# A change to a kernel

A Trainium2 kernel in raw Bass. Each change is traced through the code before it is run; then its result is given, and at the end why.

## The inputs

From the reference program:

~~~python
D_MODEL = 1024
BATCH = 1
SEQ = 256
DEPTH = 1
DEC_BATCH = 8
DEC_SEQ = 1
PAST_LEN = 2048
PAGE_SIZE = 128
N_HEADS = 8
HEAD_DIM = 64
ATTN_WIDTH = N_HEADS * HEAD_DIM
CONV_CH = D_MODEL // 2
CONV_WIDTH = 31
MOBA_BLOCK = 256
MOBA_TOPK = 3
Q_CHUNK = 16
D_FF = ((8 * D_MODEL // 3 + 255) // 256) * 256
EPS = 1e-6
NEG = -1e30
kernel_name = 'moba_conformer_hybrid_step'
_drawn_inputs = setup_inputs
def setup_inputs(seed: int = 0) -> dict:
    key = jax.random.key(seed)
    ks = jax.random.split(key, 24)
    f32 = jnp.float32
    n_pages = PAST_LEN // PAGE_SIZE
    n_used = DEC_BATCH * n_pages
    n_phys = n_used + max(1, n_used // 4)
    nrm = lambda k, shape, s: jax.random.normal(k, shape, f32) * s
    page_table = jax.random.permutation(ks[0], n_phys)[:n_used].reshape(DEC_BATCH, n_pages).astype(jnp.int32)
    w_in_cols = 3 * ATTN_WIDTH + 2 * CONV_CH + 2 * D_MODEL
    return {
        'x_prompt': nrm(ks[1], (BATCH, SEQ, D_MODEL), 1.0),
        'x_sample': nrm(ks[2], (DEC_BATCH, DEC_SEQ, D_MODEL), 1.0),
        'cache_k': nrm(ks[3], (n_phys, PAGE_SIZE, N_HEADS, HEAD_DIM), 1.0),
        'cache_v': nrm(ks[4], (n_phys, PAGE_SIZE, N_HEADS, HEAD_DIM), 1.0),
        'state_conv': nrm(ks[5], (DEC_BATCH, CONV_WIDTH - 1, CONV_CH), 0.5),
        'page_table': page_table,
        'c_prompt': nrm(ks[6], (BATCH, D_MODEL), 1.0),
        'c_sample': nrm(ks[7], (DEC_BATCH, D_MODEL), 1.0),
        'w_ada': nrm(ks[8], (D_MODEL, 6 * D_MODEL), 0.5 * D_MODEL ** -0.5),
        'b_ada': nrm(ks[9], (6 * D_MODEL,), 0.01),
        'g_norm1': 1.0 + nrm(ks[10], (D_MODEL,), 0.02),
        'w_in': nrm(ks[11], (D_MODEL, w_in_cols), D_MODEL ** -0.5),
        'g_q': 1.0 + nrm(ks[12], (HEAD_DIM,), 0.02),
        'g_k': 1.0 + nrm(ks[13], (HEAD_DIM,), 0.02),
        'w_attn_proj': nrm(ks[14], (ATTN_WIDTH, D_MODEL), ATTN_WIDTH ** -0.5),
        'w_dwconv': nrm(ks[15], (CONV_WIDTH, 1, CONV_CH), CONV_WIDTH ** -0.5),
        'b_dwconv': nrm(ks[16], (CONV_CH,), 0.01),
        'g_conv_ln': 1.0 + nrm(ks[17], (CONV_CH,), 0.02),
        'b_conv_ln': nrm(ks[18], (CONV_CH,), 0.01),
        'w_conv_proj': nrm(ks[19], (CONV_CH, D_MODEL), CONV_CH ** -0.5),
        'w_out': nrm(ks[20], (D_MODEL, D_MODEL), D_MODEL ** -0.5),
        'g_norm2': 1.0 + nrm(ks[21], (D_MODEL,), 0.02),
        'w_ffn_in': nrm(ks[22], (D_MODEL, 2 * D_FF), D_MODEL ** -0.5),
        'w_ffn_out': nrm(ks[23], (D_FF, D_MODEL), D_FF ** -0.5),
    }
def setup_inputs(seed=0):
    import zlib
    import numpy as np
    out = dict(_drawn_inputs(seed))
    spreads = {}
    factors = {'b_ada': 2.866,
     'g_norm1': 2.821,
     'g_q': 18.507,
     'g_k': 7.813,
     'b_dwconv': 8.0,
     'g_conv_ln': 23.495,
     'b_conv_ln': 48.583,
     'g_norm2': 8.0}
    for name, (base, spread) in spreads.items():
        noise = np.random.default_rng([zlib.crc32(name.encode()), seed]).standard_normal(out[name].shape)
        drawn = base * np.exp(spread * noise) if base else spread * noise
        out[name] = __import__('jax').numpy.asarray(drawn.astype(out[name].dtype))
    for name, factor in factors.items():
        out[name] = (out[name] * factor).astype(out[name].dtype)
    return out
~~~

## The kernel

This version passes the check below. Parts that the changes do not touch are left out, as marked.

~~~python
from contextlib import ExitStack
import concourse.bass as bass
from concourse import mybir
F32 = mybir.dt.float32
F32R = mybir.dt.float32r
I32 = mybir.dt.int32
U32 = mybir.dt.uint32
ALU = mybir.AluOpType
ACT = mybir.ActivationFunctionType
AX = mybir.AxisListType
P = 128
D = 1024
KD = D // P
S = 256
B = 8
# ... lines 16 to 36 left out
FAR = 1e33
SLOT = 4096
RING = 3
K_RING = 3
V_ADA, V_G1, V_G2, V_BDW, V_GLN, V_BLN, V_GQ, V_GK, V_ROWS = 0, 48, 56, 64, 68, 72, 76, 77, 78
# ... lines 42 to 48 stand in the diff
         + [(f"o{t}", f"out{t // 4}", t % 4, 0, KD) for t in range(8)]
         + [(f"f{4 * n + e}", f"fin{n}", (0, 2, 1, 3)[e], 0, KD) for n in range(FT // 2) for e in range(4)]
         + [(f"y{t}", f"fout{t}", 0, k, min(k + 8, FT)) for t in range(KD) for k in range(0, FT, 8)])
UNIT_RING = 4
AHEAD = UNIT_RING - 1
FIRST_OUT, FIRST_FFN = 2 * KD, 3 * KD
LAST_UNIT = {slot: u for u, (_, slot, _, _, _) in enumerate(UNITS)}
ADA_AFTER = {3: 4, 9: 5, 13: 6, FIRST_OUT + 1: 7, FIRST_OUT + 3: 8, FIRST_OUT + 5: 9}
ADT_AFTER = {5: 4, 11: 5, 15: 6, FIRST_OUT + 2: 7, FIRST_OUT + 4: 8, FIRST_OUT + 6: 9, FIRST_FFN + 5: 10, FIRST_FFN + 9: 11}
TOGETHER = 3
PLACE = dict(zip(SLOTS, [0, 1, 2, 0, 1, 2, 0, 1] + [n % 2 for n in range(B - 1)]))
PLACE.update(conv=2, attn=1, mod4=0, mod5=0, out0=3, mod6=2, out1=4, mod7=0, mod8=2, mod9=0, mod10=3, mod11=4)
PLACE.update({name: (1, 2, 0)[n % 3] for n, name in enumerate(x for x in SLOTS if x[0] == "f")})
BEFORE = {name: next((x for x in reversed(SLOTS[:n]) if PLACE[x] == PLACE[name]), None) for n, name in enumerate(SLOTS)}
LOADS = {name: sum(1 for x in SLOTS[:n + 1] if PLACE[x] == PLACE[name]) for n, name in enumerate(SLOTS)}
FILLS = (["c"] + [f"x{t}" for t in range(8)] + ["vec", "st0", "st1", "adt"]
         + [f"{x}{t}" for x in "qkv" for t in range(4)] + ["a0", "b0", "vn0", "vn1", "vs", "ks", "kn0", "kn1", "so", "a1", "b1"])
for _b in range(B - 1):
    FILLS.append(f"g{FIRST_GATE[_b]}")
    if _b == B - 2:
        FILLS += ["ct", "lnm"]
    FILLS.append(f"g{FIRST_GATE[_b] + 1}")
    FILLS.append(THIRD.get(_b, "lnv"))
# ... lines 72 to 83 stand in the diff
NUMBER = {name: n for n, name in enumerate(FILLS)}
SPLITS = ([("q", t, f"q{t}") for t in range(1, 4)] + [(x, t, f"{x}{t}") for x in "kv" for t in range(4)]
          + [("glu", 0, "a0"), ("glu", 2, "b0"), ("glu", 1, "a1"), ("glu", 3, "b1")])
SPLIT = {name: n for n, (_, _, name) in enumerate(SPLITS)}
ON_POOL = tuple(name for _, _, name in SPLITS if name != "q2")
ON_DVE = tuple(name for _, _, name in SPLITS if name not in ON_POOL)
# ... lines 90 to 96 stand in the diff
CONV_LOOPS = 6
CONV_PART = CT * (TAPS - 1) // CONV_LOOPS
CONV_SPLIT = (6, 6, 8)
def program(nc, x_prompt, x_sample, cache_k, cache_v, state_conv, page_table, c_prompt, c_sample,
            w_ada, b_ada, g_norm1, w_in, g_q, g_k, w_attn_proj, w_dwconv, b_dwconv,
            g_conv_ln, b_conv_ln, w_conv_proj, w_out, g_norm2, w_ffn_in, w_ffn_out,
            y_prompt, y_sample, k_prompt, v_prompt, conv_prompt, k_sample, v_sample, conv_sample):
    with ExitStack() as ctx:
# ... lines 105 to 110 left out
        def sem(name):
            return ctx.enter_context(nc.semaphore(name))
# ... lines 113 to 123 left out
        ident = sb("ident", [P, P])
# ... lines 125 to 136 left out
        vec = vt[:, 0:V_ROWS]
        taps = vt[:, V_ROWS:].rearrange("p (t c) -> p t c", c=CT)
        modT = sb("modT", [P, 48, B + 1])
        cT = sb("cT", [P, KD, 32])
# ... lines 141 to 147 left out
        mrow = sb("mrow", [P, 2, P])
# ... lines 149 to 152 left out
        cmp1, cmp2 = (mrow[0:H, 0, 64 * e:64 * e + 64].rearrange("p (m n) -> p m n", m=NB) for e in range(2))
# ... lines 154 to 227 left out
        qbc = [pb("qbc0"), pb("qbc1")]
        chain = pb("chain")
        psS = pb("psS")
        psT = pb("psT")
# ... lines 232 to 237 stand in the diff
        spread_max, spread_sum = small[:, 0:H], small[:, 16:16 + H]
        pv, pvT, ownT = chain, psT[:, 384:392], small[:, 256:256 + AT * B]
        vec_in, x_in, c_in, st_in, pt_in = sem("vec_in"), sem("x_in"), sem("c_in"), sem("st_in"), sem("pt_in")
        w_full = [sem(f"w_full{n}") for n in range(RING + 2)]
        k_full = [sem(f"k_full{n}") for n in range(K_RING)]
# ... lines 243 to 248 stand in the diff
        pool_step = sem("pool_step")
        acc_full = sem("acc_full")
        acc_free = [sem("acc_free0"), sem("acc_free1")]
        dve_step = sem("dve_step")
# ... lines 253 to 270 left out
        ps_ready, pb_ready, pe_ready, pn_ready = sem("ps_ready"), sem("pb_ready"), sem("pe_ready"), sem("pn_ready")
# ... lines 272 to 282 left out
        def bank_of(name):
            return qbc[int(name[1]) - 2] if name in ("f2", "f3") else acc[NUMBER[name] % 2]
        def when_full(eng, name):
            eng.wait_ge(acc_full, NUMBER[name] + 1)
            return bank_of(name)
        def freed(ins, name):
            return ins.then_inc(acc_free[NUMBER[name] % 2], 1)
        def wait_freed(eng, name):
            eng.wait_ge(acc_free[NUMBER[name] % 2], NUMBER[name] // 2 + 1)
# ... lines 292 to 294 left out
        def unit(u):
            _, slot, t, k0, k1 = UNITS[u]
            n, kn = PLACE[slot], FT if slot[:4] == "fout" else 4 if slot in ("conv", "attn") else KD
# ... lines 298 to 300 left out
        def unit_place_free(eng, u):
            if u >= UNIT_RING:
# ... lines 303 to 306 left out
                else:
                    eng.wait_ge(acc_full, NUMBER[name] + 1)
# ... lines 309 to 320 left out
        def _(sp):
            def load(name):
                dst = slot_at(name)
                before = BEFORE[name]
                if name == "conv":
                    sp.wait_ge(k_used, STEPS // CH * (CH * B - 1))
                if name == "mod4":
                    sp.wait_ge(v_full[CH - 1], 16 * B)
                if name == "out0":
                    sp.wait_ge(v_used, CH * B)
                if name == "out1":
                    sp.wait_ge(pp_ready, B)
                    sp.wait_ge(ownt_ready, 1)
                if before is not None:
                    if before[:3] == "ada":
# ... lines 336 to 341 stand in the diff
                kind, num = name.rstrip("0123456789"), int(name[len(name.rstrip("0123456789")):] or 0)
                def cols(w, c0, n_):
                    return w[:, c0:c0 + n_].rearrange("(k p) n -> p k n", p=P)
                glu0 = 3 * A
                if kind == "ada":
                    parts = [(dst.rearrange("p (k n) -> p k n", k=2),
                              w_ada[2 * P * num:2 * P * num + 2 * P, 0:2 * D].rearrange("(k p) n -> p k n", p=P))]
                elif kind == "mod":
                    parts = [(full, cols(w_ada, 512 * num, 512))]
                elif kind in ("q", "k", "v"):
                    parts = [(full, cols(w_in, A * "qkv".index(kind), A))]
                elif kind == "glu":
                    parts = [(full[:, :, 0:2 * P], cols(w_in, glu0, 2 * P)),
                             (full[:, :, 2 * P:4 * P], cols(w_in, glu0 + C, 2 * P))]
                elif kind == "mix":
                    wide = P * (3 if THIRD.get(num, "")[:1] == "g" else 2)
                    parts = [(full[:, :, 0:wide], cols(w_in, glu0 + 2 * C + P * FIRST_GATE[num], wide))]
                    if num < 4:
                        parts.append((full[:, :, 2 * P:3 * P], cols(w_in, glu0 + C * (num % 2) + P * (num // 2 + 2), P)))
                elif kind in ("conv", "attn"):
                    w = w_conv_proj if kind == "conv" else w_attn_proj
                    parts = [(dst.rearrange("p (k n) -> p k n", k=4), w.rearrange("(k p) n -> p k n", p=P))]
                elif kind == "out":
                    parts = [(full, cols(w_out, 512 * num, 512))]
                elif kind == "fin":
# ... lines 367 to 374 left out
                for d, s in parts:
                    sp.dma_start(d, s).then_inc(w_full[PLACE[name]], 16)
            load(SLOTS[0])
            for t in range(2):
                sp.dma_start(xn[:, t, :], x_prompt[0, t * P:(t + 1) * P, :]).then_inc(x_in, 16)
            sp.dma_start(xn[0:B, 2, :], x_sample[:, 0, :]).then_inc(x_in, 16)
            sp.dma_start(ptable[:, :], page_table.rearrange("(o b) p -> o (b p)", o=1).to_broadcast([P, B * PG]))\
# ... lines 382 to 384 left out
            for e in range(2):
                for t in range(3):
                    wait_freed(sp, f"y{t}{e}")
                    half = slice(512 * e, 512 * e + 512)
                    dst = y_prompt[0, t * P:(t + 1) * P, half] if t < 2 else y_sample[:, 0, half]
                    sp.dma_start(dst, yn[0:dst.shape[0], t, half]).then_inc(stored, 16)
            sp.wait_ge(stored, 16 * 15)
        @block.gpsimd
        def _(pool):
# ... lines 394 to 399 left out
            step(g.memset(ident[:, :], 0.0))
            g.affine_select(out=ident[:, :], in_=ident[:, :], compare_op=ALU.not_equal, fill=1.0,
# ... lines 402 to 482 left out
            def add_taps(b, part):
                for i in conv_part(b, part):
# ... lines 485 to 488 left out
                    g.tensor_tensor(cvT[:, t, 0:S], cvT[:, t, 0:S], cprod[:, i % CONV_RING, :], ALU.add)\
                        .then_inc(conv_added, 1)
            pool.wait_ge(rows_ready, 1)
            pool.wait_ge(acc_full, NUMBER["vec"] + 1)
# ... lines 493 to 497 left out
            for name in ON_POOL:
# ... lines 499 to 503 left out
                if name == "v0":
                    pool.wait_ge(acc_full, NUMBER[LAST_FILL["k"]] + 1)
# ... lines 506 to 512 left out
            for b in range(B):
                add_taps(b, 0)
                if b == 0:
                    pool.wait_ge(acc_full, NUMBER["b1"] + 1)
# ... lines 517 to 525 left out
        def _(act):
            def func(out, in_, f, **kw):
                return nc.scalar.activation(out, in_, f, **kw)
            act.dma_start(cn[0:1, :], c_prompt).then_inc(c_in, 16)
            act.dma_start(cn[1:B + 1, :], c_sample).then_inc(c_in, 16)
            act.wait_ge(c_in, 32)
            func(cn, cn, ACT.Silu).then_inc(c_silu, 1)
            act.wait_ge(consts, 2)
            bank = when_full(act, "c")
# ... lines 535 to 543 stand in the diff
            for t in range(3):
                rows = slice(0, P if t < 2 else B)
                func(squares[t][rows, :], xn[rows, t, :], ACT.Square, accum_out=rowsq[rows, t:t + 1]).then_inc(row_sq, 1)
            act.wait_ge(row_sq, 3)
            func(rowfac, rowsq, ACT.Sqrt, scale=1.0 / D, bias=eps[:, :]).then_inc(row_root, 1)
            def root(name, n, dst):
                bank = when_full(act, name)
                freed(func(dst, bank[:, 0:R], ACT.Sqrt, scale=1.0 / n, bias=eps[:, :]), name)
            act.dma_start(conv_sample[:, 0:TAPS - 2, :], state_conv[:, 1:TAPS - 1, :]).then_inc(stored, 16)
            bank = when_full(act, "vec")
            freed(func(vt[:, :], bank[:, 0:V_ROWS + TAPS * CT], ACT.Copy), "vec")
            act.wait_ge(ada_used, 4)
            for m in range(2):
                func(firstrows[:, P * m:P * m + P], modbank[m][:, 0:P], ACT.Copy).then_inc(rows_of_mod, 1)
            def raw(name, t):
                bank = when_full(act, f"{name}{t}")
                freed(func(qkvT[:, "qkv".index(name) * 4 + t, :], bank[:, 0:R], ACT.Copy), f"{name}{t}")
# ... lines 561 to 566 left out
            def high(name):
# ... lines 568 to 570 left out
                if SPLIT[name] >= PRE_RING:
                    act.wait_ge(acc_full, NUMBER[SPLITS[SPLIT[name] - PRE_RING][2]] + 1)
                func(part, w, ACT.Copy).then_inc(phi_ready, 1)
            act.wait_ge(gs1_ready, 1)
            for t in range(H_BY_DVE, KD):
                func(hT[:, t, 0:S], hT[:, t, 0:S], ACT.Identity, scale=gs[:, t, 0:1], bias=modT[:, t, 0:1])\
                    .then_inc(h_by_act, 1)
            high("q1")
            for t in range(KD):
# ... lines 580 to 582 left out
                func(hhi[:, t, :], hT[:, t, :], ACT.Copy).then_inc(hhi_ready, 1)
# ... lines 584 to 597 left out
            func(qroot, chain[:, 0:32].rearrange("p (t b) -> p t b", t=4), ACT.Sqrt, scale=1.0 / DH, bias=eps[:, :])\
# ... lines 599 to 605 left out
            func(qsplit[32:32 + B, :], psS[32:32 + B, :], ACT.Copy).then_inc(qs_ready, 1)
            func(qsplit[0:B, :], psS[0:B, :], ACT.Copy).then_inc(qs_ready, 1)
            func(snat, psS[0:B, :].rearrange("p (a n) -> p a n", a=2), ACT.Copy).then_inc(qs_ready, 1)
# ... lines 609 to 671 left out
            def split_weights(u):
                if u < len(UNITS):
# ... lines 674 to 676 left out
                    func(whi[:, place, 0:n, :], w, ACT.Copy).then_inc(whi_ready, 1)
            def conv_rows():
                act.wait_ge(ln_s, 1)
                for t in range(CT):
                    func(cvT[:, t, :], cvT[:, t, :], ACT.Silu, scale=vec[:, V_GLN + t:V_GLN + t + 1],
                         bias=vec[:, V_BLN + t:V_BLN + t + 1]).then_inc(cv_ready, 1)
                act.wait_ge(stored, 16 * 9)
                for t in range(CT):
                    act.wait_ge(cv_ready, t + 1)
                    func(chi[:, t, :], cvT[:, t, :], ACT.Copy).then_inc(rhi_ready, 1)
            def values(b):
                act.wait_ge(v_used, CH * (b + 1))
                func(pvm[:, :], pv[:, :], ACT.Copy).then_inc(pvm_ready, 1)
# ... lines 690 to 693 left out
                for e in range(2):
                    rows = slice(DH * e, DH * e + DH)
                    func(oT[rows, :, S + b], pvT[rows, e:H:2], ACT.Copy).then_inc(o_ready, 1)
            for b in range(B):
# ... lines 698 to 707 left out
                act.wait_ge(pb_ready, b + 1)
# ... lines 709 to 719 left out
                for t, (c0, c1) in enumerate(((0, P), (P, 384))):
                    func(pr[:, c0:c1], pr[:, c0:c1], ACT.Copy, scale=prin[:, t:t + 1]).then_inc(pn_ready, 1)
# ... lines 722 to 727 left out
                func(prT[:, :], psT[:, 0:384], ACT.Copy).then_inc(pc_ready, 1)
# ... lines 729 to 741 left out
                func(oT[DH * j:DH * j + DH, i, 0:S], psO[DH * j:DH * j + DH, 0:S], ACT.Copy).then_inc(po_ready, 1)
# ... lines 743 to 747 left out
            def split_row(t, ready):
                act.wait_ge(ready, t + 1)
                func(xhi[:, t, :], hT[:, t, :], ACT.Copy).then_inc(xhi_ready, 1)
            for n_unit, (name, _, _, _, k1) in enumerate(UNITS):
# ... lines 752 to 755 left out
                if n_unit == 5:
                    act.wait_ge(ownt_ready, 2)
                    act.wait_ge(po_ready, B)
                    for t in range(AT):
                        func(ahi[:, t, :], oT[:, t, :], ACT.Copy).then_inc(rhi_ready, 1)
# ... lines 761 to 764 left out
                if name == f"o{KD - 1}":
                    func(es[:, 0:1], eps[:, :], ACT.Sqrt)
                    act.wait_ge(ss2_ready, 1)
                    func(rstd, chain[:, 0:R], ACT.Sqrt, scale=1.0 / D, bias=eps[:, :]).then_inc(root2_ready, 1)
                    mod_rows(10)
                    for t in range(KD):
# ... lines 771 to 773 left out
                        func(hT[:, t, 0:S], hT[:, t, 0:S], ACT.Identity, scale=gs[:, t, 0:1],
                             bias=modT[:, 24 + t, 0:1]).then_inc(h2_ready, 1)
                        split_row(t, h2_ready)
                if name[0] == "f" and int(name[1:]) % 2 == 0:
# ... lines 778 to 781 left out
                    freed(func(tmp2[:, n % 2, :], bank[:, 0:R], ACT.Silu), name)
                if name in ("y4", "y7") and k1 == FT:
                    e = int(name[1:]) // 5
                    for t in range(3):
                        rows = P if t < 2 else B
                        bank = when_full(act, f"y{t}{e}")
                        freed(func(yn[0:rows, t, 512 * e:512 * e + 512], bank[0:rows, :], ACT.Copy), f"y{t}{e}")
        @block.vector
        def _(dve):
# ... lines 791 to 801 left out
            at_lanes = mark(v.tensor_tensor(lanes[:, :], lanes[:, :], ident[:, :], ALU.mult))
            at_sel = mark(v.tensor_reduce(pageof[:, :], ident[:, :].rearrange("p (q r) -> p q r", q=PC), AX.X, ALU.add))
            dve.wait_ge(dve_step, at_lanes)
            at_lane = mark(v.tensor_reduce(lane[:, :], lanes[:, :], AX.X, ALU.add))
            dve.wait_ge(dve_step, at_sel)
            step(v.tensor_tensor(pagesel, ptable[:, :].rearrange("p (b c q) -> p b c q", b=B, q=PC),
                                 pageof[:, :].unsqueeze(1).unsqueeze(1).to_broadcast([P, B, CH, PC]), ALU.mult))
            step(v.tensor_reduce(pagesum, pagesel, AX.X, ALU.add))
            dve.wait_ge(dve_step, at_lane)
            v.tensor_scalar(rowof[:, :, :], pagesum, float(P // PC), lane[:, :], ALU.mult, ALU.add).then_inc(rows_ready, 1)
            v.tensor_reduce(quad[:, :], ident[:, :].rearrange("p (e r) -> p e r", e=QU), AX.X, ALU.add).then_inc(sel_ready, 1)
            v.tensor_reduce(stepof[:, :, :], ident[:, :].rearrange("p (c j h) -> p c h j", c=CH, h=H), AX.X, ALU.add)\
                .then_inc(sel_ready, 1)
            mark(v.tensor_scalar(bars[:, :], ident[0:H, 0:H], NEG, None, ALU.mult))
            for t in range(KD):
                bank = when_full(dve, f"x{t}")
                freed(v.tensor_copy(xT[:, t, :], bank[:, 0:R]), f"x{t}")
            dve.wait_ge(row_root, 1)
            step(v.reciprocal(rowfac, rowfac))
            for t in range(3):
                n = P if t < 2 else B
                v.tensor_scalar(rowdiag[0:n, P * t:P * t + n], ident[0:n, 0:n], rowfac[0:n, t:t + 1], None, ALU.mult)\
# ... lines 824 to 827 left out
            step(v.tensor_tensor(hT[:, :, :], xT[:, :, :], spread_factor.unsqueeze(1).to_broadcast([P, KD, R]), ALU.mult))
            def state_taps(e):
                bank = when_full(dve, f"st{e}")
                tiles = slice(2 * e, 2 * e + 2)
                w = taps[:, 0:TAPS - 1, tiles].rearrange("p n t -> p t n").unsqueeze(2).to_broadcast([P, 2, B, TAPS - 1])
                scr = cvT[:, tiles, :].rearrange("p t r -> p (t r)")[:, 0:2 * B * (TAPS - 1)].rearrange("p (t b n) -> p t b n", t=2, b=B)
                freed(v.tensor_tensor(scr, bank[:, 0:2 * B * (TAPS - 1)].rearrange("p (t b n) -> p t b n", t=2, b=B), w,
                                      ALU.mult), f"st{e}")
                wait_freed(dve, f"st{e}")
                v.tensor_reduce(cvs[:, tiles, :], scr, AX.X, ALU.add)
            wait_freed(dve, "vec")
            step(v.tensor_scalar(vec[:, V_GQ:V_GQ + 1], vec[:, V_GQ:V_GQ + 1], DH ** -0.5, None, ALU.mult))
            for e in range(2):
                state_taps(e)
            dve.wait_ge(ada_used, 4)
# ... lines 843 to 854 stand in the diff
                                     vec[:, g_row:g_row + KD].unsqueeze(2).to_broadcast([P, KD, B + 1]), ALU.mult))
            bank = when_full(dve, "adt")
            freed(v.tensor_tensor(modT[:, 0:16, :], bank[:, :].rearrange("p (t b) -> p t b", t=16)[:, :, 0:B + 1],
                                  vec[:, V_ADA:V_ADA + 16].unsqueeze(2).to_broadcast([P, 16, B + 1]), ALU.add), "adt")
            wait_freed(dve, "adt")
# ... lines 860 to 862 left out
            step(v.tensor_tensor(hT[:, :, S:R], hT[:, :, S:R], modT[:, 0:KD, 1:B + 1], ALU.add))
            for t in range(H_BY_DVE):
                v.tensor_scalar(hT[:, t, 0:S], hT[:, t, 0:S], gs[:, t, 0:1], modT[:, t, 0:1],
                                ALU.mult, ALU.add).then_inc(h_ready, 1)
# ... lines 867 to 876 left out
            v.scalar_tensor_tensor(qsn, qT[:, :, S:R], vec[:, V_GQ:V_GQ + 1], qroot, ALU.mult, ALU.mult).then_inc(qsn_ready, 1)
            dve.wait_ge(qs_ready, 1)
            v.tensor_tensor(qsplit[32:32 + B, :], psS[32:32 + B, :], qsplit[32:32 + B, :].bitcast(F32),
                            ALU.subtract).then_inc(qlo_ready, 1)
            def head_norm(n):
# ... lines 882 to 888 left out
                v.scalar_tensor_tensor(tile, tile, vec[:, g:g + 1], factor, ALU.mult, ALU.mult).then_inc(norm_read, 1)
            def multiply(b, half):
# ... lines 891 to 897 left out
                v.tensor_tensor(prod[:, :, :], k_place[chunk % K_RING][:, g:g + n, :],
                                qbc[b % 2][:, :].unsqueeze(1).to_broadcast([P, n, A]), ALU.mult).then_inc(k_used, 1)
            def add_up(b, half):
                n = PER_STEP
                dve.wait_ge(k_used, STEPS * b + half + 1)
                v.tensor_reduce(sall[:, b % 2, n * half:n * half + n, :].rearrange("p g h -> p (g h)"),
                                prod[:, :, :].rearrange("p g (h d) -> p (g h) d", d=DH), AX.X, ALU.add)\
# ... lines 905 to 917 left out
            v.memset(chain[:, :], 0.0).then_inc(chain_zero, 1)
# ... lines 919 to 921 left out
            def own_scores():
# ... lines 923 to 925 left out
                v.tensor_tensor(soq[:, 1, :].rearrange("p (b h) -> p b h", b=B),
                                soq[:, 0, 0:H].unsqueeze(1).to_broadcast([B, B, H]),
                                ident[0:B, 0:B].unsqueeze(2).to_broadcast([B, B, H]), ALU.mult).then_inc(so_ready, 1)
# ... lines 929 to 932 left out
            def samples_convolution():
# ... lines 934 to 938 left out
                v.tensor_tensor(cvT[:, :, S:R], cvT[:, :, S:R], cvs[:, :, :], ALU.add).then_inc(ln_c, 1)
# ... lines 940 to 961 left out
            for b in range(B):
# ... lines 963 to 991 left out
                v.tensor_reduce(pmx[:, 1:2], pr[:, P:384], AX.X, ALU.max, negate=True).then_inc(pb_ready, 1)
# ... lines 993 to 1024 left out
                v.tensor_scalar(dg, ident[0:H, 0:H], nmx, None, ALU.mult).then_inc(dg_ready, 1)
# ... lines 1026 to 1031 left out
                v.tensor_tensor(s1[:, :, :], s1[:, :, :], spread_max.unsqueeze(1).to_broadcast([P, PG + 1, H]),
                                ALU.add).then_inc(s2_ready, 1)
# ... lines 1034 to 1037 left out
                v.tensor_reduce(es, s1[:, 0:PG, :].rearrange("p g h -> p h g"), AX.X, ALU.add).then_inc(es_ready, 1)
# ... lines 1039 to 1065 left out
            for t in range(1, KD):
                conv_branch(t)
                if t == 1:
                    dve.wait_ge(own_ready, B)
                    step(v.tensor_tensor(powns[32:32 + B, :, :], powns[32:32 + B, :, :],
                                         ident[32:32 + B, 32:32 + B].unsqueeze(2).to_broadcast([B, B, H]), ALU.mult))
                    step(v.tensor_reduce(pown, powns[32:32 + B, :, :].rearrange("p b h -> p h b"), AX.X, ALU.add))
                    v.tensor_tensor(vrow.rearrange("p (h d) -> p h d", d=DH), vrow.rearrange("p (h d) -> p h d", d=DH),
                                    pown.unsqueeze(2).to_broadcast([B, H, DH]), ALU.mult).then_inc(ownrow_ready, 1)
                if t == 5:
                    dve.wait_ge(ownt_ready, 1)
                    dve.wait_ge(o_ready, 2 * B)
                    v.tensor_tensor(oT[:, :, S:R], oT[:, :, S:R], ownT.rearrange("p (t b) -> p t b", b=B), ALU.add)\
# ... lines 1079 to 1088 left out
            for t in range(KD):
                split_weights(KD + t + AHEAD)
                if KD + t - 1 in ADT_AFTER:
                    modulation(ADT_AFTER[KD + t - 1])
                gated = cvT[:, 2 + t % 2, :]
                bank = when_full(dve, f"ap{t}")
                freed(v.tensor_tensor(gated, bank[:, 0:R], gates[:, t, :], ALU.mult), f"ap{t}")
                wait_freed(dve, f"ap{t}")
                v.tensor_tensor(hT[:, t, :], hT[:, t, :], gated, ALU.add).then_inc(mix_ready, 1)
                if t >= 1:
                    split_row(t - 1, 0)
            def gated_add(name, gt, t, out_sem):
                bank = when_full(dve, name)
                step(v.tensor_tensor(cvs[:, 0, :], bank[:, S:R], modT[:, gt + t, 1:B + 1], ALU.mult))
                freed(v.scalar_tensor_tensor(xT[:, t, 0:S], bank[:, 0:S], modT[:, gt + t, 0:1], xT[:, t, 0:S],
                                             ALU.mult, ALU.add), name)
                v.tensor_tensor(xT[:, t, S:R], xT[:, t, S:R], cvs[:, 0, :], ALU.add).then_inc(out_sem, 1)
            split_row(KD - 1, 0)
            for t in range(8):
                split_weights(FIRST_OUT + t + AHEAD)
                if FIRST_OUT + t - 1 in ADT_AFTER:
                    modulation(ADT_AFTER[FIRST_OUT + t - 1])
                gated_add(f"o{t}", 16, t, x2_ready)
                dve.wait_ge(x2_ready, t + 1)
                wait_freed(dve, f"o{t}")
                at_square = mark(v.tensor_tensor(sq[:, t, :], xT[:, t, :], xT[:, t, :], ALU.mult))
                if t >= 1:
# ... lines 1116 to 1123 stand in the diff
            step(v.tensor_tensor(hT[:, :, S:R], xT[:, :, S:R], rstd[:, S:R].unsqueeze(1).to_broadcast([P, KD, B]),
                                 ALU.mult))
            step(v.tensor_tensor(hT[:, :, S:R], hT[:, :, S:R], gs[:, :, 1:B + 1], ALU.mult))
            step(v.tensor_tensor(hT[:, :, S:R], hT[:, :, S:R], modT[:, 24:24 + KD, 1:B + 1], ALU.add))
# ... lines 1128 to 1134 left out
            for n_unit in range(FIRST_FFN, len(UNITS)):
                split_weights(n_unit + AHEAD)
                if n_unit - 1 in ADT_AFTER:
                    modulation(ADT_AFTER[n_unit - 1])
                name, _, _, _, k1 = UNITS[n_unit]
                if name[0] == "f" and int(name[1:]) % 2 == 1:
                    n = int(name[1:]) // 2
                    bank = when_full(dve, name)
                    wait_freed(dve, f"f{2 * n}")
                    freed(v.tensor_tensor(hT[:, n % 2, :], bank[:, 0:R], tmp2[:, n % 2, :], ALU.mult), name)
# ... lines 1145 to 1154 left out
        def _(pe):
            mm = nc.tensor.matmul
            def bank_for(name):
                n = NUMBER[name]
                if n >= 2 and name not in ("f2", "f3"):
                    pe.wait_ge(acc_free[n % 2], n // 2)
                return bank_of(name)
# ... lines 1162 to 1168 left out
            bank = bank_for("c")
            n9 = B + 1
            for t in range(KD):
                ins = nc.tensor.transpose(bank[:, n9 * t:n9 * t + n9], cn[:, P * t:P * t + P], ident[0:n9, 0:n9])
            ins.then_inc(acc_full, 1)
            def sums(name, src, nk, lhsT=ones):
                bank = bank_for(name)
                for k in range(nk):
                    ins = mm(bank[:, 0:R], lhsT[:, :], src[:, k, :], start=k == 0, stop=k == nk - 1)
# ... lines 1178 to 1193 stand in the diff
                    for m in range(4):
                        for t in range(4):
                            c = 512 * m + P * t
                            ins = mm(modbank[m][32 * t:32 * t + 32, 0:P], cT[:, kk, :], w[:, kk % 2, c:c + P],
                                     start=kk == 0, stop=kk == KD - 1)
# ... lines 1199 to 1202 left out
            for t in range(KD):
                bank = bank_for(f"x{t}")
                for r in range(2):
                    nc.tensor.transpose(bank[:, P * r:P * r + P], xn[:, r, P * t:P * t + P], ident[:, :])
                nc.tensor.transpose(bank[:, S:R], xn[0:B, 2, P * t:P * t + P], ident[0:B, 0:B]).then_inc(acc_full, 1)
            pe.wait_ge(consts, 2)
            pe.wait_ge(row_diag, 3)
            for t in range(3):
                n = P if t < 2 else B
                ins = mm(spread_factor[:, P * t:P * t + n], ones[0:n, :], rowdiag[0:n, P * t:P * t + n], start=True, stop=True)
            ins.then_inc(row_spread, 1)
            pe.wait_ge(vec_in, 16 * 11)
            bank = bank_for("vec")
            nc.tensor.transpose(bank[:, 0:V_ROWS], vecn, ident[0:V_ROWS, 0:V_ROWS])
            nc.tensor.transpose(bank[:, V_ROWS:V_ROWS + TAPS * CT], tapn, ident[0:TAPS * CT, 0:TAPS * CT]).then_inc(acc_full, 1)
            pe.wait_ge(st_in, 32)
            for e in range(2):
                bank = bank_for(f"st{e}")
                for t in range(2):
                    for r in range(2):
                        c = 240 * t + 120 * r
                        ins = nc.tensor.transpose(bank[:, c:c + 120], stn[:, r, P * (2 * e + t):P * (2 * e + t) + P],
                                                  ident[0:120, 0:120])
                ins.then_inc(acc_full, 1)
            for n in range(1, 4):
                first_modulation(n)
            bank = bank_for("adt")
            for m in range(4):
# ... lines 1231 to 1234 left out
                ins = nc.tensor.transpose(bank[:, P * m:P * m + P], firstrows[:, P * m:P * m + P], ident[:, :])
            ins.then_inc(acc_full, 1)
            def tile(name, w, t, src, k0=0, k1=KD):
                bank = bank_for(name) if k0 == 0 else acc[NUMBER[name] % 2]
                for k in range(k0, k1):
                    if name == "q0" and k < H_BY_DVE:
                        pe.wait_ge(h_ready, k + 1)
                    elif name == "q0":
                        pe.wait_ge(h_by_act, k - H_BY_DVE + 1)
                    ins = mm(bank[:, 0:R], w[:, k, P * t:P * t + P], src[:, k, :], start=k == 0, stop=k == KD - 1)
                if k1 == KD:
                    ins.then_inc(acc_full, 1)
            def split(name, k0=0, k1=KD):
# ... lines 1248 to 1250 left out
                bank = bank_for(name) if k0 == 0 else acc[NUMBER[name] % 2]
                for k in range(k0, k1):
                    if name == "q1":
                        pe.wait_ge(hlo_ready, k + 1)
                    mm(bank[:, 0:R], high[:, k, :], hlo[:, k, :], start=k == 0, stop=False)
                    mm(bank[:, 0:R], low[:, k, :], hhi[:, k, :], start=False, stop=False)
                    ins = mm(bank[:, 0:R], high[:, k, :], hhi[:, k, :], start=False, stop=k == KD - 1)
                if k1 == KD:
                    ins.then_inc(acc_full, 1)
            def to_rows(name, src, c0, n):
# ... lines 1261 to 1263 left out
                ins.then_inc(acc_full, 1)
# ... lines 1265 to 1270 left out
            def prompt_scores(h):
                rws, t = slice(DH * (h % 2), DH * (h % 2) + DH), h // 2
                pe.wait_ge(pb_ready, h)
                mm(psS[:, 0:P], qT[rws, t, 0:P], kT[rws, t, 0:P], start=True, stop=True)
                mm(psS[:, P:384], qT[rws, t, P:S], kT[rws, t, 0:S], start=True, stop=True).then_inc(ps_ready, 1)
# ... lines 1276 to 1301 left out
            mm(chain[:, 0:32], halves[:, :], qsq.rearrange("p t b -> p (t b)"), start=True, stop=True).then_inc(qsq_summed, 1)
# ... lines 1303 to 1342 left out
            ins.then_inc(acc_full, 1)
# ... lines 1344 to 1348 left out
            def split_unit(u, hi, lo, ready=None):
# ... lines 1350 to 1359 left out
                ins.then_inc(acc_full if k1 == nk else part_used, 1)
# ... lines 1361 to 1381 left out
            for b in range(B):
# ... lines 1383 to 1392 left out
                for c in range(CH):
                    ins = mm(gate_[:, QU * c:QU * c + QU], stepof[:, c, :], gsT[:, :], start=True, stop=True)
                ins.then_inc(gate_ready, 1)
                if b == 0:
                    pe.wait_ge(so_ready, 1)
                    bank = bank_for("so")
                    mm(bank[:, 0:B * H], ones[0:B, :], soq[:, 1, :], start=True, stop=True).then_inc(acc_full, 1)
# ... lines 1400 to 1409 left out
                mm(mask_, posal[:, 0, :], posal[:, 1, :], start=True, stop=False)
                for e in range(QU):
                    ins = mm(mask_.rearrange("p (c j h) -> p c j h", c=CH, h=H), inquad[0:H, e, :],
                             blocks[:, e].unsqueeze(2).to_broadcast([H, CH, PC, H]), start=False, stop=e == QU - 1)
# ... lines 1414 to 1419 left out
                nc.tensor.transpose(turned_, m1, ident[:, :]).then_inc(m1t_ready, 1)
# ... lines 1421 to 1424 left out
                mm(spread_max, ones[0:H, :], dg, start=True, stop=True).then_inc(mb_ready, 1)
# ... lines 1426 to 1430 left out
                for t in range(3):
                    ins = nc.tensor.transpose(psT[:, P * t:P * t + P], pr[:, P * t:P * t + P], ident[:, :])
# ... lines 1433 to 1440 left out
                mm(spread_sum, ones[:, :], es, start=True, stop=True).then_inc(tot_ready, 1)
                rws, vcols = slice(DH * j, DH * j + DH), slice(DH * b, DH * b + DH)
                pe.wait_ge(pc_ready, b + 1)
                mm(psO[rws, 0:S], vnat[:, 0, vcols], prT[:, 0:S], start=True, stop=False)
                mm(psO[rws, P:S], vnat[:, 1, vcols], prT[:, S:384], start=False, stop=True).then_inc(pp_ready, 1)
# ... lines 1446 to 1449 left out
                        pe.wait_ge(ln_c, 2)
                        sums("lnv", lnsq, CT)
                    prompt_scores(b + 1)
                if b in THIRD:
                    tile(THIRD[b], mix, 2, hT, k1=4)
            def square_sum():
                pe.wait_ge(x2_sq, KD - 1)
                mm(chain[:, 0:R], ones[:, :], sq[:, 0, :], start=True, stop=True).then_inc(ss2_ready, 1)
            weigh_values(B - 1)
            conv_unit(0)
            conv_unit(1)
            turn_values(B - 1)
            for t in range(2, KD):
                conv_unit(t)
                if t == 4:
                    pe.wait_ge(ownrow_ready, 1)
                    for k in range(AT):
                        ins = mm(ownT[:, B * k:B * k + B], vrow[:, P * k:P * k + P], ident[32:32 + B, 32:32 + B],
# ... lines 1468 to 1478 left out
            first = range(FIRST_FFN, FIRST_FFN + TOGETHER)
            for n in first:
                pe.wait_ge(wlo_ready, n + 1)
            banks = [bank_for(UNITS[n][0]) for n in first]
            for k in range(KD):
                pe.wait_ge(xlo_ready, KD + k + 1)
                for n, bank in zip(first, banks):
                    place = n % UNIT_RING
                    mm(bank[:, 0:R], whi[:, place, k, :], xlo[:, k, :], start=k == 0, stop=False)
                    mm(bank[:, 0:R], wlo[:, place, k, :], xhi[:, k, :], start=False, stop=False)
                    ins = mm(bank[:, 0:R], whi[:, place, k, :], xhi[:, k, :], start=False, stop=k == KD - 1)
                    if k == KD - 1:
                        ins.then_inc(acc_full, 1)
            for n in range(FIRST_FFN + TOGETHER, FIRST_FFN + 2 * FT):
                split_unit(n, xhi, xlo)
                modulation_after(n)
            for n in range(FIRST_FFN + 2 * FT, len(UNITS)):
# ... lines 1496 to 1523 left out
~~~

## The check

Each version is built for the chip and then run in the instruction-level simulator with its race detector on. The run must end, and the outputs must be finite and agree with the reference within bounds. A version can fail by a data race, a semaphore race, a deadlock, NaN or inf, wrong values, a read of memory that it has not written, or a refusal by the build. The simulator fills memory that was never written with NaN and refuses most reads of bytes that still belong to an earlier tile.

## Change 1, to the kernel above

~~~diff
--- before.py
+++ after.py
@@ -42,7 +42,7 @@
 THIRD = {0: "a2", 1: "b2", 2: "a3", 3: "b3", 4: "g10", 5: "g13"}
 FIRST_GATE = (0, 2, 4, 6, 8, 11, 14)
 SLOTS = (["ada0", "ada1", "ada2", "ada3", "q", "k", "v", "glu"] + [f"mix{n}" for n in range(B - 1)]
-         + ["conv", "attn", "mod4", "mod5", "out0", "mod6", "out1", "mod7", "mod8", "mod9"]
+         + ["conv", "attn", "mod4", "out0", "mod5", "mod6", "out1", "mod7", "mod8", "mod9"]
          + ["fin0", "mod10", "fin1", "mod11", "fin2"] + [f"fin{n}" for n in range(3, FT // 2)]
          + [f"fout{n}" for n in range(KD)])
 UNITS = ([(f"{name}{t}", slot, t, 0, 4) for name, slot in (("cp", "conv"), ("ap", "attn")) for t in range(8)]
@@ -72,12 +72,6 @@
 for _u, (_name, _, _, _k0, _) in enumerate(UNITS):
     if _k0 == 0:
         FILLS.append(_name)
-    if _u in ADA_AFTER:
-        FILLS.append(f"ada{ADA_AFTER[_u]}")
-    if _u in ADT_AFTER:
-        FILLS.append(f"adt{ADT_AFTER[_u]}")
-    if _u == FIRST_FFN - 1:
-        FILLS += ["ada10", "ada11"]
     if _u == LAST_UNIT["fout4"]:
         FILLS += ["y00", "y10", "y20"]
 FILLS += ["y01", "y11", "y21"]
@@ -90,7 +84,6 @@
 PRE_RING = 4
 H_BY_DVE = 5
 LAST_FILL = {"q": "q3", "k": "k3", "v": "v3", "glu": "b1"}
-LAST_FILL.update({f"mod{n}": f"ada{n}" for n in range(4, 12)})
 for _b in range(B - 1):
     LAST_FILL[f"mix{_b}"] = THIRD.get(_b, f"g{FIRST_GATE[_b] + 1}")
 CONV_RING = 4
@@ -232,6 +225,7 @@
         small = pb("small")
         psO = psT
         firstrows, modbank = prod[:, 0, :], [qbc[0], qbc[1], psS, psT]
+        modrow_bank, modcol_bank = psS[:, 0:P], psS[:, P:2 * P]
         spread_factor = small[:, 0:R]
         normbank = [psS, psT, chain, small, psS, psT]
         sums_, gate_, mask_, turned_ = small[:, 0:QU], small[0:H, 8:8 + NB], small[:, 0:P], small[0:H, P:2 * P]
@@ -243,6 +237,7 @@
         v_full = [sem(f"v_full{n}") for n in range(CH)]
         k_used, v_used = sem("k_used"), sem("v_used")
         ada_used, rows_of_mod = sem("ada_used"), sem("rows_of_mod")
+        mod_full, mod_copied, mod_turned_full, mod_added = sem("mod_full"), sem("mod_copied"), sem("mod_turned_full"), sem("mod_added")
         consts = sem("consts")
         lanes_ready, rows_ready, sel_ready = sem("lanes_ready"), sem("rows_ready"), sem("sel_ready")
         prod_ready, conv_added = sem("prod_ready"), sem("conv_added")
@@ -336,6 +331,8 @@
                         sp.wait_ge(ada_used, int(before[3:]) + 1)
                     elif before in LAST_UNIT:
                         sp.wait_ge(wlo_ready, LAST_UNIT[before] + 1)
+                    elif before[:3] == "mod":
+                        sp.wait_ge(mod_full, int(before[3:]) - 3)
                     else:
                         sp.wait_ge(acc_full, NUMBER[LAST_FILL[before]] + 1)
                 full = dst.rearrange("p (k n) -> p k n", k=KD)
@@ -535,9 +532,9 @@
             freed(func(cT[:, :, 0:B + 1], bank[:, 0:KD * (B + 1)].rearrange("p (k b) -> p k b", k=KD), ACT.Copy), "c")
             def mod_rows(n):
                 if n >= 6:
-                    act.wait_ge(acc_full, NUMBER[f"adt{n - 2}"] + 1)
-                bank = when_full(act, f"ada{n}")
-                freed(func(mrow[:, n % 2, :], bank[:, 0:P], ACT.Copy), f"ada{n}")
+                    act.wait_ge(mod_turned_full, n - 5)
+                act.wait_ge(mod_full, n - 3)
+                func(mrow[:, n % 2, :], modrow_bank, ACT.Copy).then_inc(mod_copied, 1)
             act.wait_ge(x_in, 48)
             squares = [prod[:, 1:3, :].rearrange("p a n -> p (a n)"), hT[:, 0:4, :].rearrange("p t r -> p (t r)")[:, 0:D],
                        hT[:, 4:8, :].rearrange("p t r -> p (t r)")[:, 0:D]]
@@ -843,12 +840,11 @@
             for m in range(2, 4):
                 v.tensor_copy(firstrows[:, P * m:P * m + P], modbank[m][:, 0:P]).then_inc(rows_by_dve, 1)
             def modulation(n):
-                bank = when_full(dve, f"adt{n}")
-                ins = v.tensor_tensor(modT[:, 4 * n:4 * n + 4, :],
-                                      bank[:, 0:P].rearrange("p (t b) -> p t b", t=4)[:, :, 0:B + 1],
-                                      vec[:, V_ADA + 4 * n:V_ADA + 4 * n + 4].unsqueeze(2).to_broadcast([P, 4, B + 1]),
-                                      ALU.add)
-                freed(ins, f"adt{n}")
+                dve.wait_ge(mod_turned_full, n - 3)
+                v.tensor_tensor(modT[:, 4 * n:4 * n + 4, :],
+                                modcol_bank.rearrange("p (t b) -> p t b", t=4)[:, :, 0:B + 1],
+                                vec[:, V_ADA + 4 * n:V_ADA + 4 * n + 4].unsqueeze(2).to_broadcast([P, 4, B + 1]),
+                                ALU.add).then_inc(mod_added, 1)
             def norm_scale(g_row, scale):
                 step(v.tensor_scalar(gs[:, :, :], modT[:, scale:scale + KD, :], 1.0, None, ALU.add))
                 step(v.tensor_tensor(gs[:, :, :], gs[:, :, :],
@@ -1116,8 +1112,7 @@
                     dve.wait_ge(dve_step, at_square)
                     v.tensor_tensor(sq[:, 0, :], sq[:, 0, :], sq[:, t, :], ALU.add).then_inc(x2_sq, 1)
                     dve.wait_ge(x2_sq, t)
-            wait_freed(dve, "adt8")
-            wait_freed(dve, "adt9")
+            dve.wait_ge(mod_added, 6)
             norm_scale(V_G2, 32)
             dve.wait_ge(root2_ready, 1)
             step(v.reciprocal(rstd, rstd))
@@ -1178,16 +1173,20 @@
                 ins.then_inc(acc_full, 1)
             def modulation(n):
                 w = slot_ready(f"mod{n}")
-                bank = bank_for(f"ada{n}")
+                if n == 4:
+                    pe.wait_ge(pb_ready, B)
+                else:
+                    pe.wait_ge(mod_copied, n - 4)
                 for kk in range(KD):
                     for t in range(4):
-                        ins = mm(bank[32 * t:32 * t + 32, 0:P], cT[:, kk, :], w[:, kk, P * t:P * t + P],
+                        ins = mm(modrow_bank[32 * t:32 * t + 32, :], cT[:, kk, :], w[:, kk, P * t:P * t + P],
                                  start=kk == 0, stop=kk == KD - 1)
-                ins.then_inc(acc_full, 1)
+                ins.then_inc(mod_full, 1)
             def mod_turned(n):
-                wait_freed(pe, f"ada{n}")
-                bank = bank_for(f"adt{n}")
-                nc.tensor.transpose(bank[:, 0:P], mrow[:, n % 2, :], ident[:, :]).then_inc(acc_full, 1)
+                pe.wait_ge(mod_copied, n - 3)
+                if n > 4:
+                    pe.wait_ge(mod_added, n - 4)
+                nc.tensor.transpose(modcol_bank, mrow[:, n % 2, :], ident[:, :]).then_inc(mod_turned_full, 1)
             def first_modulation(n):
                 w = slot_ready(f"ada{n}", 2)
                 for kk in range(2 * n, 2 * n + 2):
~~~

### Trace

1. The hunks, in order.
- `SLOTS`: "out0" moves before "mod5"; this touches the load order, `BEFORE` and `LOADS`.
- `FILLS`: ada4..11 and adt4..11 leave; `NUMBER`, the `acc` parity and the `acc_full` counts change.
- `LAST_FILL`: the mod entries leave.
- `modrow_bank` = `psS[:, 0:P]` and `modcol_bank` = `psS[:, P:2*P]`, two column ranges of one tensor.
- New semaphores: `mod_full`, `mod_copied`, `mod_turned_full`, `mod_added`.
- `load`: waits for `mod_full` when the previous slot is a mod slot.
- ACT `mod_rows`: reads `modrow_bank`, writes `mrow[:, n % 2]`.
- DVE `modulation`: reads `modcol_bank`, writes `modT`.
- DVE: `mod_added >= 6` replaces two `wait_freed`.
- PE `modulation` and `mod_turned`: write the two ranges.

2. Does the slot reorder break a chain? Place 0 holds mod4, mod5, mod7, mod9, then f-slots. Place 3 holds out0, mod10, and place 4 holds out1, mod11. Swapping out0 (place 3) with mod5 (place 0) changes no order within a place, so `BEFORE` and `LOADS` keep their values. out0 waits for `v_used >= CH * B`, which PE reaches by `weigh_values(B - 1)`, before unit 0. mod5 is first needed after unit 9, so the swap forms no cycle.

3. Are the new load waits right? `modulation(n)` brings `mod_full` to n-3. mod5 follows mod4 and waits for 1. mod7 follows mod5 and waits for 2. mod8 follows mod6 on place 2 and waits for 3. mod9 follows mod7 and waits for 4. The f-slots take places 1, 2, 0: fin1 follows mod8 (wait 5) and fin2 follows mod9 (wait 6). Each wait names the last matmul that reads the slot.

4. Does the parity survive? Every name goes through `NUMBER`. Sixteen fills leave, all before "y00". Before f0 the removed fills are ada4..9, adt4..9, ada10 and ada11, fourteen in all, so f0..f5 keep their parity. "f2" and "f3" use `qbc` but still count on `acc_free` through `freed`. The counts stay consistent.

5. The schedule on PE. `FIRST_OUT` = 16 and `FIRST_FFN` = 24.
- `modulation` 4..9 follows units 3, 9, 13, 17, 19, 21.
- `mod_turned` 4..11 follows units 5, 11, 15, 18, 20, 22, 29, 33.
- The old `FILLS` put ada10 and ada11 after unit 23, so both follow it in that order. The calling lines are left out.

6. Is the first write to psS ordered after the earlier users? `modulation(4)` waits for `pb_ready >= B`. DVE increments `pb_ready` on the reduce over `pr[:, P:384]`. The read of psS that fills `pr` is left out, but `prompt_scores` reuses psS behind the same `pb_ready` wait, and B = 8 covers the last head. That hand-over holds.

7. The row range. `modulation(n)` waits for `mod_copied >= n - 4`, which is the copy of n-1. ACT waits for `mod_full >= n - 3`. For n = 11 PE waits for `mod_copied >= 7`, which is `mod_rows(10)`. That copy waits for `mod_full >= 7` and for `mod_turned_full >= 5` (the transpose for 8), both earlier on PE. Each quadrant `32 * t` has its own accumulation group, and no transpose falls inside one. The byte-level order closes.

8. The column range and `mrow`. `mod_turned(n)` waits for `mod_copied >= n - 3` (its own row copy) and for `mod_added >= n - 4` (the DVE read of n-1). ACT overwrites `mrow[:, n % 2]` after `mod_turned_full >= n - 5`, the transpose of n-2. `mod_added >= 6` covers n = 4..9, which includes `modT[:, 32:40]` read by `norm_scale(V_G2, 32)`. By address, every access is ordered.

9. Do the two ranges share a bank? psS takes `psS[:, P:384]` as one matmul output, so both ranges, bytes 0..511 and 512..1023 of each partition, lie in one 2 KiB bank on all four quadrants. The Trainium skill, "PSUM — Partial Sum Buffer", states that two engines on one bank and quadrant collide even at disjoint columns, reads included. It says to guard by bank and not by address. The pairs to test are PE `modulation(n+1)` writing the row range against DVE `modulation(n)` reading the column range, and ACT `mod_rows(n+1)` against the same DVE read.

10. n = 4 against 5. DVE reads for 4 in the ap loop when `KD + t - 1` = 5, which gives t = -2, so that call lies in the left-out conv branch. The PE write for 5 follows unit 9. In the printed loop `modulation(ADT_AFTER[u - 1])` comes just before the fill of unit u is consumed. If the conv branch matches, the read of 4 precedes the freeing of cp6, and `bank_for` of unit 8 waits for that. That branch is not printed, so the pair stays open without a finding.

11. n = 5 against 6. DVE runs `modulation(5)` at t = 4, just before `when_full(dve, "ap4")` (unit 12). PE issues `modulation(6)` after unit 13. With the ada and adt fills gone, the units are consecutive fills, so `bank_for("ap5")` waits only for ap3 (unit 11) to be freed. That happens before DVE's `modulation(5)`. `mod_copied >= 2` concerns ACT alone, and the mod6 load follows the conv slot through `wlo_ready`. The waits inside `split_unit` are left out. A weight wait for unit 13 would be met by `split_weights(13)`, issued at t = 2, also before the read. No printed line orders the PE write after the DVE read.

12. n = 7 against 8. `mod_turned(7)` follows unit 18. DVE runs `modulation(7)` at t = 3, before `gated_add("o3")` (unit 19). PE runs unit 19 behind the freeing of o1, and then `modulation(8)` behind `mod_copied >= 4`, already met. `split_weights(19)` ran at t = 0. The mod8 load waits only for `mod_full >= 3`. PE therefore writes psS columns 0..127 with nothing linking it to DVE's read of columns 128..255. The first wait on `mod_added >= 4` comes in `mod_turned(8)`, after unit 20, which is too late.

13. The same gap repeats for 8 against 9 (DVE at t = 5, PE after unit 21). ACT's `mod_rows(8)` waits on PE semaphores only, so it inherits the missing order against DVE's read for 7. In the old code each fill owned a whole `acc` bank until `freed`, and that guard left with the fills.

14. Weighing. The slot waits, the semaphore counts and the byte-level hand-overs close, and no cycle appears among the printed lines. The operands are legal. One fault remains: PE writes and ACT reads of psS are unordered against DVE reads of other columns of the same bank. It shows first for 5 against 6, and again for 7 against 8 and 8 against 9. The missing order is in the semaphore graph on every schedule, while a true overlap in time depends on timing. The forecast is a PSUM bank conflict, reported as a data race.

Verdict before the run: it fails with a data race (chance of passing: 22 in 100).

### Result

The version failed with a data race.

~~~text
PsumBankConflict: PSUM bank conflict (core 0): PE WRITE(psS) and the earlier DVE READ(psS) both use PSUM bank 5, partitions 0-31, and nothing orders them: the earlier instruction is DVE instruction #363 and engine PE is only synchronized with DVE instructions through #359.
Prior Instruction I-2666 : DVE TensorTensor wait:S[mod_turned_full]>=2 out=[dt.float32@modT_set+180:[[432, 128], [1, 36]]] in=[dt.float32@psS_set+128:[[512, 128], [32, 4], [1, 9]], dt.float32@vt_set+20:[[202, 128], [1, 4], [0, 9]]] op=AluOpType.add  update:S[mod_added]++1
Current Instruction I-4844 :  PE Matmult wait:S[mod_copied]>=2 out=[dt.float32@psS_set:[[512, 32], [1, 128]]] in=[dt.float32@wring_set+8192:[[12288, 128], [1, 128]], dt.float32@cT_set:[[256, 128], [1, 32]]] start_tensor_calc=True stop_tensor_calc=False tile_size=(128, 32) tile_position=(0, 0) 
~~~

## Trying a fix

Step 11 found this: PE's wait `mod_copied>=2` is n = 6, DVE's `mod_turned_full>=2` is n = 5, both in psS, bank 5. Row matmuls need `mod_added`, capped at 6 because `modulation(11)` precedes `mod_turned(10)`; that transpose also waits for ACT's eighth copy.

~~~diff
--- before.py
+++ after.py
@@ -1178,4 +1178,5 @@
                 else:
                     pe.wait_ge(mod_copied, n - 4)
+                    pe.wait_ge(mod_added, min(n - 4, 6))
                 for kk in range(KD):
                     for t in range(4):
@@ -1184,5 +1185,5 @@
                 ins.then_inc(mod_full, 1)
             def mod_turned(n):
-                pe.wait_ge(mod_copied, n - 3)
+                pe.wait_ge(mod_copied, 8 if n == 10 else n - 3)
                 if n > 4:
                     pe.wait_ge(mod_added, n - 4)
~~~

Each row write for n = 5 to 10 now follows the DVE read of n - 1, and ACT's copy inherits that order. The copy of 11 precedes transpose 10. The waits up to 10 look reachable by the unit order. The main risk was hidden before: `modulation(11)` needs `mod_rows(10)`, which ACT runs behind `ss2_ready`; if a left-out PE line puts `square_sum` later, the run deadlocks. Chance of passing: 70 in 100.

The patched version passed the check.

The run confirms that the two PE waits satisfy the race detector and that no deadlock follows, so the `ss2_ready` risk did not arise. It does not prove the wait for 8 alone. The patch cures the bank conflict and was not run on a chip. It gives up the overlap of row matmuls with DVE's preceding read. That `modulation(11)` precedes `mod_turned(10)` rests on left-out calls and the removed `FILLS` lines.

## Why change 1 failed

The rule that decides the case comes from the Trainium skill, "PSUM — Partial Sum Buffer": two engines in one bank and quadrant collide even at disjoint columns, so the guard goes by bank and quadrant; both ranges here cover all four quadrants of one bank.

In the original kernel each ada and adt fill took a whole `acc` bank through `bank_for`, behind `acc_free`.

On a chip an overlap in time would raise `PSUM_COLLISION` (status 1004) and could corrupt `modT` (not run).

The trace in hindsight. Steps 9 and 11 decide the case and hold: step 9 set the rule, and step 11 found the reported pair.

Step 11 rested on the left-out waits of `split_unit`; the message settles that none reaches that read. Step 10 left 4 against 5 open on the unprinted conv branch; the report of a later pair makes an order there likely. Steps 2, 5 and 6 leaned on left-out lines, and the patched version passes with those places unchanged. The gaps in steps 12 and 13 were not reported by a run of their own and also depend on unprinted PE and ACT waits.

The trace skipped 6 against 7 (DVE at t = 0, PE after unit 17), which likely has the same gap. It also skipped 9 against 10 (DVE at t = 7, PE likely after unit 23). That pair is ordered if `square_sum` comes before `modulation(10)` on PE, because its wait `x2_sq >= KD - 1` is met only by an increment that follows DVE's read for 9; the calling lines are left out, so it stays open. The pairs in step 9 also leave out PE's transpose against ACT's row copy, such as `mod_turned(10)` beside `mod_rows(11)`.

To carry over. When a change places two hand-over buffers in disjoint columns of one PSUM bank, on quadrants that they share, test each engine's access to either range against the other engines' accesses to both ranges. Semaphores that order each range by itself can leave the next write to one range free to meet a read of the other.
